# A change to a kernel

A Trainium2 kernel in Tile. Each change is traced through the code before it is run; then its result is given, and at the end why.

## The inputs

From the reference program:

~~~python
D_MODEL = 1024
BATCH = 1
SEQ = 512
DEPTH = 2
HEAD_DIM = 64
MIX_WIDTH = D_MODEL
ATT_Q_HEADS = (MIX_WIDTH // 2) // HEAD_DIM
ATT_KV_HEADS = 2
ATT_GROUP = ATT_Q_HEADS // ATT_KV_HEADS
ATT_WIDTH = ATT_Q_HEADS * HEAD_DIM
ATT_KV_WIDTH = ATT_KV_HEADS * HEAD_DIM
WINDOW = 128
BLOCK = 128
RWKV_HEADS = (MIX_WIDTH // 4) // HEAD_DIM
RWKV_WIDTH = RWKV_HEADS * HEAD_DIM
DECAY_LORA = 64
ICLR_LORA = 64
GATE_LORA = 128
RWKV_GN_EPS = 64e-5
CONV_WIDTH = MIX_WIDTH - ATT_WIDTH - RWKV_WIDTH
CONV_K = 3
ATT_PROJ_WIDTH = ATT_WIDTH + 2 * ATT_KV_WIDTH
RWKV_SIZES = (RWKV_WIDTH, RWKV_WIDTH, RWKV_WIDTH, DECAY_LORA, ICLR_LORA, GATE_LORA)
RWKV_PROJ_WIDTH = 3 * RWKV_WIDTH + DECAY_LORA + ICLR_LORA + GATE_LORA
CONV_PROJ_WIDTH = 3 * CONV_WIDTH
PROJ_WIDTH = ATT_PROJ_WIDTH + RWKV_PROJ_WIDTH + CONV_PROJ_WIDTH
D_FF = 2816
N_MOD = 9
EPS = 1e-6
kernel_name = "hymba_style_hybrid_swa_rwkv7_shortconv_macaron_adaln"
_drawn_inputs = setup_inputs
def setup_inputs(seed: int = 0) -> dict:
    key = jax.random.key(seed)
    ks = iter(jax.random.split(key, 32))
    nrm = lambda shape, s: jax.random.normal(next(ks), shape, jnp.float32) * s
    L, D = DEPTH, D_MODEL
    return {
        'x': nrm((BATCH, SEQ, D), 1.0),
        'c': nrm((BATCH, D), 1.0),
        'w_ada': nrm((L, D, N_MOD * D), 0.1 * D ** -0.5),
        'b_ada': nrm((L, N_MOD * D), 0.01),
        'g_ffn1': 1.0 + nrm((L, D), 0.05),
        'w_ffn1_in': nrm((L, D, 2 * D_FF), D ** -0.5),
        'w_ffn1_out': nrm((L, D_FF, D), D_FF ** -0.5),
        'g_mix': 1.0 + nrm((L, D), 0.05),
        'w_mix_in': nrm((L, D, PROJ_WIDTH), D ** -0.5),
        'w_mix_out': nrm((L, MIX_WIDTH, D), MIX_WIDTH ** -0.5),
        'att_q_gain': 1.0 + nrm((L, HEAD_DIM), 0.05),
        'att_k_gain': 1.0 + nrm((L, HEAD_DIM), 0.05),
        'att_sinks': nrm((L, ATT_Q_HEADS), 1.0),
        'rwkv_mu': jax.random.uniform(next(ks), (L, RWKV_PROJ_WIDTH), jnp.float32),
        'rwkv_w0': jax.random.uniform(next(ks), (L, RWKV_WIDTH), jnp.float32, -6.0, -1.0),
        'rwkv_w_w2': nrm((L, DECAY_LORA, RWKV_WIDTH), 0.1 * DECAY_LORA ** -0.5),
        'rwkv_a0': nrm((L, RWKV_WIDTH), 0.1),
        'rwkv_a_w2': nrm((L, ICLR_LORA, RWKV_WIDTH), 0.1 * ICLR_LORA ** -0.5),
        'rwkv_g_w2': nrm((L, GATE_LORA, RWKV_WIDTH), GATE_LORA ** -0.5),
        'rwkv_k_k': 1.0 + nrm((L, RWKV_WIDTH), 0.1),
        'rwkv_k_a': 1.0 + nrm((L, RWKV_WIDTH), 0.1),
        'rwkv_r_k': nrm((L, RWKV_HEADS, HEAD_DIM), 0.1),
        'rwkv_gn_w': 1.0 + nrm((L, RWKV_WIDTH), 0.05),
        'rwkv_gn_b': nrm((L, RWKV_WIDTH), 0.01),
        'conv_w': nrm((L, CONV_K, CONV_WIDTH), CONV_K ** -0.5),
        'g_ffn2': 1.0 + nrm((L, D), 0.05),
        'w_ffn2_in': nrm((L, D, 2 * D_FF), D ** -0.5),
        'w_ffn2_out': nrm((L, D_FF, D), D_FF ** -0.5),
    }
def setup_inputs(seed=0):
    import zlib
    import numpy as np
    out = dict(_drawn_inputs(seed))
    spreads = {}
    factors = {'att_q_gain': 6.777,
     'att_k_gain': 7.327,
     'att_sinks': 12.419,
     'rwkv_w_w2': 8.0,
     'rwkv_a0': 3.526,
     'rwkv_a_w2': 3.645,
     'rwkv_gn_w': 3.338,
     'rwkv_gn_b': 8.0}
    for name, (base, spread) in spreads.items():
        noise = np.random.default_rng([zlib.crc32(name.encode()), seed]).standard_normal(out[name].shape)
        drawn = base * np.exp(spread * noise) if base else spread * noise
        out[name] = __import__('jax').numpy.asarray(drawn.astype(out[name].dtype))
    for name, factor in factors.items():
        out[name] = (out[name] * factor).astype(out[name].dtype)
    return out
~~~

## The kernel

This version passes the check below. Parts that the changes do not touch are left out, as marked.

~~~python
import math
from contextlib import ExitStack, contextmanager, nullcontext
import concourse.bass as bass
import concourse.tile as tile
from concourse import mybir
from concourse._compat import with_exitstack
F32 = mybir.dt.float32
F32R = mybir.dt.float32r
I32 = mybir.dt.int32
AF = mybir.ActivationFunctionType
ALU = mybir.AluOpType
AXL = mybir.AxisListType
ORDER = mybir.DependencyInfo(mybir.DependencyClass.Sync, mybir.DependencyReason.DATA)
P = 128
D = 1024
T = 512
L = 2
KD = D // P
# ... lines 19 to 22 left out
NB = T // P
CH = 64
NC = T // CH
HB = math.exp(-0.5) / 2
BASE = 16
QE = False
TILES = ("key", "value", "q0", "q1", "q2", "q3", "lo", "k0", "r0", "v0", "c0", "u0", "o0", "k1", "r1", "v1", "gate", "c1", "u1", "o1")
STEPS = ("c0","w1","S00","x0","w1","C00","x1","c1","w1",4,"q0","q1",4,"q2","q3","D01","x2","x3","T0",4,"q4","q5","D02","x4","x5",4,"q6","q7",2,"T1",2,"u","D03","v","x6","x7","D11",2,"r","S10",1,"a0","a1","C10",1,"n0","n1","a2","l0","a3","l1","n2","n3",2,"S12","a4","l2","a5","l3",2,"C12","S13","n4","n5","a6","l4","a7","l5",2,"C13","n6","n7",1,"l6","l7",1)
PAD = 26
# ... lines 32 to 43 stand in the diff
    for name, w in spec:
        cols[name] = (n, n + w)
        n += w
    return cols, n
PAR, NPAR = _columns((
# ... lines 49 to 57 left out
def trunk_kernel(ctx, tc, ins, out, layers=L, phases=("ffn1", "mix", "ffn2")):
# ... lines 59 to 63 left out
    wp = ctx.enter_context(tc.tile_pool(name="wp", bufs=3))
# ... lines 65 to 69 left out
    dram = ctx.enter_context(tc.tile_pool(name="dram", bufs=1, space=bass.MemoryType.DRAM))
    tt, stt, ts = nc.vector.tensor_tensor, nc.vector.scalar_tensor_tensor, nc.vector.tensor_scalar
    act, mm = nc.scalar.activation, nc.tensor.matmul
    def E(name="e", dt=F32):
        return sp.tile([P, T], dt, name=name, tag="e", bufs=4)
    BANKS = ("mm", "r0", "r1", "x")
    turn = [0]
    def psum(shape, name, tag="x"):
        return ps.tile(shape, F32, name=name, tag=tag, bufs=2)
    def psmm(tags=("mm",)):
        turn[0] += 1
        return psum([P, T], "ps_mm", tags[turn[0] % len(tags)])
    def mm3(acc, w, k, x, sl, start, stop):
        wH, wL, xH, xL = w[0][:, k], w[1][:, k], x[0][:, sl], x[1][:, sl]
        mm(acc, wH, xH, start=start, stop=False)
        mm(acc, wH, xL, start=False, stop=False)
        mm(acc, wL, xH, start=False, stop=stop)
    def mm6(acc, w, k, x, start, stop):
        for n, (a, b) in enumerate(((0, 0), (0, 1), (1, 0))):
            for sl in HALVES:
                mm(acc[:, sl], w[a][:, k], x[b][:, sl], start=start and n == 0 and sl is HALVES[0], stop=stop and n == 2, skip_group_check=True)
    def split(hi, lo, src):
        nc.scalar.copy(hi, src)
        return nc.vector.tensor_sub(lo, src, hi.bitcast(F32))
# ... lines 94 to 97 left out
    HALVES = (slice(0, T // 2), slice(T // 2, T))
# ... lines 99 to 112 left out
    nc.scalar.copy(ones_r, ones_f)
    ones = ones_r.bitcast(F32)
# ... lines 115 to 137 left out
    def ada_dot(out_, w, crep):
        stt(w, w, 1.0, crep, ALU.mult, ALU.mult, accum_out=out_)
    silu_c = []
    def ada_plan(plan, bufs, crow):
# ... lines 142 to 151 left out
        def dot(p, behind=None):
            n = done[0]
            if n == len(last) or last[n][0] != p:
                return
            l, i, k = last[n][2]
            if (l, i) not in mod:
                mod[l, i] = const.tile([P, KD], F32, name=f"mod{l}_{i}")
            k0 = begun.setdefault((l, i), k)
            with tc.issue_after(behind.ins) if behind else nullcontext():
                ada_dot(mod[l, i][:, k : k + 1], rows[n], crow[0])
                if k == KD - 1 or n == len(last) - 1:
                    v = mod[l, i][:, k0 : k + 1]
                    tt(v, v, prm(l, "b_ada")[:, i * KD + k0 : i * KD + k + 1], ALU.add)
            done[0] += 1
            load(p)
        return load, dot
    def new_ss():
        return sp.tile([P, T], F32, name="ss", tag="ss")
    def add_ss(ss, i, sl=ALL):
        if ss is None:
            return
        if i == 0:
            act(ss[:, sl], h[0][:, sl], AF.Square)
        else:
            sq = square(i, sl)
            tt(ss[:, sl], ss[:, sl], sq, ALU.add)
    def square(i, sl):
        sq = E("sq")[:, sl]
        act(sq, h[i][:, sl], AF.Square)
        return sq
    def norm(l, g, ish, isc, ss, whole_=False):
        hn = [rows_of(k, ("hnH", "hnL")) for k in range(KD)]
        gm = small_.tile([P, KD], F32, name="gmod", tag="gmod")
# ... lines 185 to 194 stand in the diff
            rstd[sl.start] = r
        def spread(sl):
            r, pt = rstd[sl.start], psum([P, T // 2], "ps_rstd", "r0" if sl.start and not whole_ else "x")
            for b in range(2):
                mm(pt[:, b * P : (b + 1) * P], r[:, b : b + 1].to_broadcast([P, P]), cst("ident"), start=True, stop=True)
            rstd[sl.start] = pt
        queue = []
        def apply(sl, ks):
            for i in ks:
# ... lines 204 to 206 left out
                queue.append((i, sl, t, sh, act(a, t, AF.Identity, bias=sh)))
                if len(queue) > 1:
                    low()
        def low():
            i, sl, t, sh, a = queue.pop(0)
            return a, stt(hn[i][1][:, sl], t, sh, hn[i][0][:, sl].bitcast(F32), ALU.add, ALU.subtract)
        return hn, scale, stats, spread, apply, low
# ... lines 214 to 224 stand in the diff
    def behind_all(marks):
        with ExitStack() as stack:
            for m in marks:
                stack.enter_context(tc.issue_after(m.ins))
            yield
    def projector(srcs, hn, tags, pts=None, ahead=0, ready=None):
        ws, marks = ready or ([], ())
        def fetch(n):
            with behind_all(marks):
                ws.extend(load_w(s) for s in srcs[len(ws) : n])
        if pts is None:
            pts = [psum([P, T], "ps_mm", tag) for tag in ("mm", "mm", "r1")]
            first_, second_ = lead[0]
            lead[0] = HALVES
            for sl in (first_, second_):
                for k in range(KD):
                    for w, pt in zip(ws, pts):
                        mm3(pt[:, sl], w, k, hn[k], sl, k == 0 and sl is first_, k == KD - 1 and sl is second_)
                    yield
        else:
            ws.extend(None for _ in pts)
            fetch(len(pts) + 2)
        n0 = len(pts)
        fetch(n0 + ahead)
        yield from pts
# ... lines 250 to 256 stand in the diff
            yield pt
    def residual(pt, i, gate, ss, sl=ALL):
        done = stt(h[i][:, sl], pt, gate[:, i : i + 1], h[i][:, sl], ALU.mult, ALU.add)
        add_ss(ss, i, sl)
        return done
    def last_residual(pt, i, gate, ss, sl):
        residual(pt, i, gate, None, sl)
        return None if ss is None else square(i, sl)
    HAND = {mybir.EngineType.DVE, mybir.EngineType.Activation}
    def close(tiles, gate, ss, steps, raws):
        stats, spread, apply, low, ahead = steps
        lo_, hi_ = HALVES
        def run(pt, seq, sl, first, at=()):
            for n, (w, k, x) in enumerate(seq):
                mm3(pt, w, k, x, sl, first and n == 0, n == len(seq) - 1)
                for m, f in at:
                    if m == n:
                        f()
        def half(i, pt, sl):
            return last_residual(pt, i, gate, ss, sl)
        def into_ss(sq, sl):
            if sq is not None:
                tt(ss[:, sl], ss[:, sl], sq, ALU.add)
# ... lines 280 to 294 stand in the diff
            into_ss(sq, hi_)
            pt = bank()
# ... lines 297 to 304 stand in the diff
            ahead(3, raws[1])
            apply(hi_, range(4, KD))
            return low()
    def ffn(l, w_in, w_pair, w_s, hn, im, ss, upcoming, then, ready, first=None, late=None):
        H2 = T // 2
        NP = NF // 2
        NU = (NP + 1) // 2
        lo_, hi_ = HALVES
        with tc.tile_pool(name="act", bufs=1) as ap_:
            com = {n: tuple(ap_.tile([P, 4, H2], F32R, name=x, tag="com", bufs=8) for x in ("comH", "comL")) for n in ("P1", "P2", "T3", "T4")}
            ap_.tile([P, (512 - GAP) // 4], F32, name="gap", tag="gap")
            R = [ap_.tile([P, 2, 2, T], F32, name="raw", tag="raw", bufs=NU) for _ in range(NU)]
            spare = [R[-2][:, 0], R[-2][:, 1], R[-1][:, 0], R[-1][:, 1]]
            flat = lambda x: x.rearrange("p i t -> p (i t)")
            n_first = 4 if first else 2
            tiles = (t for t in projector([w_in[l, j, g] for j in range(2 * n_first) for g in range(2)], hn, BANKS[:3], first, 1, ready) if t is not None)
            waiting, done, after, low = [], [None], [None], [None]
            def queue_behind(*marks):
                return behind_all([m for m in marks if m])
            def hl(w):
                pair = tuple(wp.tile([P, KD, P], F32R, name=x, tag=x, bufs=4) for x in ("wH", "wL"))
                low[0] = split(*pair, w)
                return pair
            order = {}
            def raw(src, tag=None, name=None, after_=None):
                w = (ap_.tile if tag else wp.tile)([P, KD, P], F32, name=tag or "wraw", tag=tag or "wraw", bufs=1 if tag else 2)
                with queue_behind(after[0], order.get(after_)):
                    order[name] = nc.sync.dma_start(w, src)
                return w
            def corner(X):
                return tt(X[:, 0, hi_], X[:, 1, hi_], X[:, 0, hi_], ALU.subtract)
            sums = {}
            def whole(n):
                for m, k in enumerate((2 * n, 2 * n + 4)):
# ... lines 339 to 345 stand in the diff
                    x1, x2, y = spare[2 * n], spare[2 * n + 1], q[:, 2 * n : 2 * n + 2]
                    if name == "P1":
                        tt(y, x1[:, :, lo_], x1[:, :, hi_], ALU.subtract)
                    elif name == "P2":
                        stt(y, x2[:, :, hi_], -1.0, sums["P1"][:, 2 * n : 2 * n + 2], ALU.mult, ALU.subtract)
                    elif name == "T3":
                        tt(y, x2[:, :, hi_], x1[:, :, hi_], ALU.subtract)
                    else:
                        stt(y, y, -1.0, x2[:, :, lo_], ALU.mult, ALU.subtract)
                split(*com[name], q)
            P1, P2, T3, T4 = ([tuple(t[:, k] for t in com[n]) for k in range(4)] for n in ("P1", "P2", "T3", "T4"))
            B11, B21, B22 = ([tuple(t[:, sl] for t in hn[k0 + k]) for k in range(4)] for k0, sl in ((0, lo_), (4, lo_), (4, hi_)))
            def prod(pt, w, x, start, parts=(0, 1)):
                for i in parts:
                    for k in range(4):
                        wH, wL = (t[:, 4 * i + k] for t in w)
                        mm(pt[:, i], wH, x[k][0], start=start and i + k == 0, stop=False, skip_group_check=True)
                        mm(pt[:, i], wH, x[k][1], start=False, stop=False, skip_group_check=True)
                        last = mm(pt[:, i], wL, x[k][0], start=False, stop=k == 3, skip_group_check=True)
# ... lines 365 to 368 left out
            load_rows, dot_ = ada_plan(list(DOTS[l, im].items()), [flat(R[n // 2][:, n % 2]) for n in range(4, 4 + 8)], crow)
            def begin_rows():
                crow.append(ap_.tile([P, D], F32, name="crow", tag="crep", bufs=1))
                nc.sync.dma_start(crow[0], silu_c[0])
            def dots(behind, p):
                dot_(p, behind)
            def pair_in(p):
                load_rows(p)
                A = lambda g, kh: w_pair[l, p, g, kh]
                turns = ("r0", "r1") if p % 2 else ("r1", "r0")
                pD, pF, pG = (psum([P, 2, H2], n, t) for n, t in zip(("ps_d", "ps_f", "ps_g"), ("mm",) + turns))
# ... lines 380 to 382 left out
                S = raw(A(1, 0), ("sum0", "sum1")[p % 2], after_="a00")
# ... lines 384 to 386 left out
                prod(pF, S_, P1, True)
                up = half_("up")
                taken = nc.scalar.copy(up, pF)
                a00 = raw(A(0, 0), ("first", "third")[p % 2], "a00")
                prod(pD, hl(a00), B11, True)
                s1 = half_("s1") if alone else pG
                copied = nc.scalar.copy(s1, pD)
# ... lines 394 to 398 left out
                if alone:
                    a01 = raw(A(0, 1))
# ... lines 401 to 405 left out
                dots(done[0], p)
                with queue_behind(taken if alone else None):
                    second = hl(S)
                with queue_behind(front if alone else None):
                    middle = prod(pD, second, P2, False)
                s2 = half_("s2")
                order["s2"] = nc.scalar.copy(s2, pD)
# ... lines 413 to 415 left out
                else:
                    a01 = raw(A(0, 1))
# ... lines 418 to 424 left out
                dots(mark, p)
# ... lines 426 to 430 left out
                dots(mark, p)
                third = hl(a00)
                prod(pD, third, T3, False)
                mark = tt(up, pD, up, ALU.add)
                dots(mark, p)
                tt(X[:, :, hi_], up, s2, ALU.mult)
                mark = corner(X)
                dots(mark, p)
                def rest(between=None):
                    prod(pD, hl(raw(A(1, 1))), T4, False)
                    if between:
                        between()
                    return tt(X[:, :, lo_], gate, pD, ALU.mult)
                waiting.append(rest)
# ... lines 445 to 448 left out
            def sum_of(u):
                n, src = 4 * size[u], [w_s[l, 1, kh, :, tall[u]].rearrange("p k m c -> p (k m) c") for kh in range(2)]
                if u < 5:
                    S_[u] = ap_.tile([P, KD, P], F32, name="sum", tag=("sum1", "third", "crep", "first", "sum0")[u], bufs=1)
                else:
                    S_[u] = hnp.tile([P, 4, P], F32, name="rowk", tag="hn")
                queued(nc.sync, S_[u][:, :n], src[0])
                queued(nc.gpsimd, S_[u][:, :n], src[1], accum_op=ALU.add)
                ready_["S", u] = [S_[u][:, :n]]
            def out_product(rest):
# ... lines 459 to 504 left out
                            w = ap_.tile([P, KD, P], F32, name="sum", tag=("sum1", "third", "crep", "first", "sum0")[u], bufs=1)
# ... lines 506 to 517 left out
                def weights(name, u):
                    if name == "A3" and u > 1:
                        w = ap_.tile([P, 2, KD, P], F32R, name="wHL", tag="raw", bufs=NU)
                        pair = (w[:, 0], w[:, 1])
                    elif name == "A3":
                        pair = tuple(ap_.tile([P, KD, P], F32R, name=x, tag="com", bufs=8) for x in ("wH", "wL"))
                    else:
                        pair = tuple(wp.tile([P, KD, P], F32R, name=x, tag=x, bufs=4) for x in ("wH", "wL"))
                    at = 0
# ... lines 527 to 533 left out
                def parts(u):
                    return (R[u][:, : size[u], i, sl] for i in range(2) for sl in (lo_, hi_))
                def halves(name, u):
# ... lines 537 to 543 left out
                    src = {"a": a, "b": b, "c": c, "d": d}.get(name)
                    if src is None:
                        src = E("xsum").rearrange("p (i t) -> p i t", i=2)[:, : size[u]]
# ... lines 547 to 573 left out
                def run(q, us, ms):
                    pt, start = plan[q][2:4]
                    for m in ms:
                        for u in us:
                            (wH, wL), x = ready_[q, u]
                            for k in range(size[u]):
                                for n, (w, y) in enumerate(((wH, 0), (wH, 1), (wL, 0))):
                                    mm(pt[m // 2][:, m % 2], w[:, 4 * k + m], x[:, y, k], start=start and u + k + n + m % 2 == 0, stop=u == NU - 1 and n == 2, skip_group_check=True)
                def finish(q, ms):
                    pt = plan[q][2]
                    for half, sl, ends in plan[q][4]:
                        for m in ms:
                            i = 4 * half + m
                            marks[0] = stt(h[i][:, sl], pt[m // 2][:, m % 2], cg[:, i : i + 1], h[i][:, sl], ALU.mult, ALU.add)
                            if ends and ss is None:
                                queued(nc.sync, out[i, :, sl], h[i][:, sl])
                            elif ends:
                                add_ss(ss, i, sl)
# ... lines 592 to 595 left out
                rest(begin_loads)
                if ss is not None:
                    act(E("none")[:, :1], R[-1][:, 0, 0, :1], AF.Sqrt, bias=vals["eps"], scale=0.0)
                def unit(t):
                    q, u = units[t]
                    if q in (5, 6) and u >= NU - 2:
                        if u == NU - 1:
                            for g in range(2):
                                for m in (2 * g, 2 * g + 1):
                                    run(q, (NU - 2, NU - 1), (m,))
                                    if q == 6:
                                        yield m
                                if q == 5:
                                    nc.scalar.copy(pG[g], pD[g])
                    else:
                        run(q, (u,), range(4))
                        if q == 0 and u == NU - 1:
                            for g in range(2):
                                nc.scalar.copy(pG[g], pD[g])
                end = 6 * NU
                def step(t):
# ... lines 617 to 620 left out
                    if q == 4 and u:
                        a, d, b, c = parts(u - 1)
                        tt(b, a, b, ALU.subtract)
                    if q == 5 and not u:
                        a, d, b, c = parts(NU - 1)
# ... lines 626 to 630 left out
                if ss is None:
# ... lines 632 to 640 left out
                stats, spread, apply, low_, ahead = then()
                silu = im == 6
                def update(q, ms):
                    pt = plan[q][2]
                    half, sl, _ = plan[q][4][0]
                    for m in ms:
                        i = 4 * half + m
# ... lines 648 to 650 left out
                def total(sqs, sl):
                    for sq in sqs:
                        tt(ss[:, sl], ss[:, sl], sq, ALU.add)
# ... lines 654 to 656 left out
                with tc.manual_schedule(engines=HAND):
                    load("W", 1)
                    prepare(end - 2)
                    ahead(0, early[0], True)
                    prepare(end - 1)
                    ahead(1, early[1], True)
# ... lines 663 to 666 left out
                    sqs = squares(hi_, range(4))
                    total(sqs, hi_)
                    nothing(end)
                    ahead(2, early[2], True)
                    prepare(end + 1)
                    nothing(end + 1)
                    stats(hi_)
# ... lines 674 to 676 left out
                    spread(hi_)
                    prepare(end + 3)
                    nothing(end + 3)
                    nothing(end + 4)
                    apply(hi_, range(4))
                    for n, m in enumerate(unit(len(units) - 1)):
                        update(6, (m,))
# ... lines 684 to 691 stand in the diff
                    spread(lo_)
                    apply(lo_, range(KD))
                    ahead(3, early[3], True)
                    lead[0] = (hi_, lo_)
                    low_()
                    return ()
            when = dict(zip((9, 11, 12, 13, 14, 15) if first else range(6), (0, 1, "P1", "P2", "T3", "T4")))
            beside = lambda m: m in when and (combine if type(when[m]) is str else whole)(when[m])
            for p in range(NP):
                if p < n_first:
                    X = R[p // 2][:, p % 2]
                    for i in range(2):
                        j = 2 * p + i
                        pg = next(tiles)
                        beside(2 * j)
                        pu = next(tiles)
                        if j == 1 and not first:
                            load_rows(1)
# ... lines 710 to 715 stand in the diff
                            up = E("up")
                            tt(s, pg, rstd, ALU.mult)
                            act(s, s, AF.Silu, bias=bias[:, 2 * j : 2 * j + 1])
                            stt(up, pu, -1.0, rstd, ALU.mult, ALU.mult)
                            mark = stt(X[:, i], up, bias[:, 2 * j + 1 : 2 * j + 2], s, ALU.subtract, ALU.mult)
# ... lines 721 to 726 left out
                        if first:
                            for _ in range(5 - i if p == 1 else 3):
                                dots(mark, p)
# ... lines 730 to 736 left out
    def mix(l, hn, ss, mp, then, ready):
# ... lines 738 to 740 left out
        def pair(name):
# ... lines 742 to 752 left out
        def headsum(src, name, tag="x"):
            pt = psum([P, T], name, tag)
            mm(pt, cst("bones"), src, start=True, stop=True)
            return pt
        def behind(m, other):
            if other is not None:
                tc.add_manual_dep(m.ins, other.ins.name, ORDER, reason="neighbours on the array run together")
        chunks = lambda t: t.rearrange("p (c t) -> p c t", t=CH)
# ... lines 761 to 768 left out
        got = {}
        def shifted(pt, j, z):
            act(z, pt, AF.Copy, scale=got["om"][:, j : j + 1])
            got["moved"] = stt(z[:, 1:], pt[:, : T - 1], mu[:, j : j + 1], z[:, 1:], ALU.mult, ALU.add)
            return z
        def products():
            tiles = projector([wi[l, n] for n in range(20)], hn, ("mm",), ready=ready)
            later = []
            def tile_():
                pt = None
                while pt is None:
                    pt = next(tiles)
                    if pt is None:
# ... lines 782 to 792 left out
            got.update(om=om, w0h=w0h, a0h=a0h)
            qr = mp.tile([P, 4, T], F32, name="qr", tag="qr")
            rq = small("rq", NB * 8)
            got.update(qr=qr, rq=rq)
            sqs, yc, conv, seen = [], [], {}, set()
            into = {"r": r_, "k": k_, "v": v_}
            own = [U(1, n, [P, D]) for n in ("crow", "wada", "wada", "wada")]
# ... lines 800 to 805 stand in the diff
                kind, q = name[0], int(name[1]) if name[1:].isdigit() else None
                if name == "key":
                    sq = EA("ksq")
                    act(sq, pt, AF.Square)
                    kt = A("kt")
                    nc.scalar.copy(kt, pt)
                    got["kt"] = kt
                    def scale_key(sq, kt):
                        pk = headsum(sq, "ps_ks")
                        rk = EA("rk")
                        act(rk, pk, AF.Sqrt, bias=vals["eps"], scale=1.0 / CH)
                        nc.vector.reciprocal(rk, rk)
                        stt(kt, kt, gqk, rk, ALU.mult, ALU.mult)
                    later.append([2, lambda sq=sq, kt=kt: scale_key(sq, kt)])
                elif name == "value":
                    vr = EA("vr")
                    nc.scalar.copy(vr, pt)
                    yield
                    pv = psum([P, NB, P], "ps_vt")
                    for b in range(NB):
                        nc.tensor.transpose(pv[:, b], vr[:, b * P : (b + 1) * P], cst("ident"))
                    got["V"] = blocks(A("V"))
                    nc.scalar.copy(got["V"], pv)
                elif kind == "q":
                    nc.scalar.copy(qr[:, q], pt)
                    got["moved"] = lows[0]
# ... lines 832 to 837 stand in the diff
                            for i in range(4):
# ... lines 839 to 850 stand in the diff
                elif kind in into:
                    into[kind][q] = shifted(pt, {"r": 0, "k": 2, "v": 4}[kind] + q, S(q, kind))
                elif name == "gate":
                    gd = shifted(pt, 7, mp.tile([P, T], F32, name="gd", tag="gd"))
                    act(gd, gd, AF.Tanh, scale=0.5)
                    ts(gd, gd, 0.5, 0.5, ALU.mult, ALU.add)
                    got["gd"] = gd
                elif kind == "c":
                    cc = EA("conv_c")
                    nc.scalar.copy(cc, pt)
# ... lines 861 to 865 left out
                    ts(cv, u, cwp[:, 4 + q : 5 + q], None, ALU.mult)
                    stt(cv[:, 1:], u[:, : T - 1], cwp[:, 2 + q : 3 + q], cv[:, 1:], ALU.mult, ALU.add)
                    stt(cv[:, 2:], u[:, : T - 2], cwp[:, q : q + 1], cv[:, 2:], ALU.mult, ALU.add)
                    conv[q] = cv
                else:
# ... lines 871 to 878 stand in the diff
                    if seen >= {"lo", f"k{q}", f"r{q}", f"v{q}"}:
                        done.add(f"rwkv{q}")
            xs = [pair(f"y{k}") for k in range(6)]
            for k in (4, 5):
                split(*xs[k], yc[k - 4])
# ... lines 884 to 888 left out
            got["xs"] = xs
            for i in range(KD - 2):
                w = load_w(wo1[l, i, :, :6], 6)
                pt = psmm()
# ... lines 893 to 897 left out
            for i in (6, 7):
                hl = tuple(mp.tile([P, KD, P], F32R, name=x, tag="u0", bufs=4) for x in ("wH", "wL"))
                last.append((i, load_w(wo1[l, i], KD, None, hl), psmm()))
            got["last"] = last
            for i, w, pt in last:
                for n, k in enumerate((4, 0, 1, 2, 3, 5)):
# ... lines 904 to 906 left out
        def rwkv(q):
            R = f"r{q}"
            c1 = slice(q, q + 1)
            cw = slice(q * P, (q + 1) * P)
            lo = got["lo"]
            pw, pa = (psum([P, T], n, R) for n in ("ps_w", "ps_a"))
            with tc.manual_schedule(engines={mybir.EngineType.PE}):
                for sl in HALVES:
                    for pt, r in ((pw, rows[0]), (pa, rows[1])):
                        mm(pt[:, sl], lw[r, cw], lo[r, sl], start=True, stop=True, skip_group_check=True)
            yield 1.7
            kp = prm(l, "kk")[:, c1]
            sq = EQ(q, "kksq")
            act(sq, k_[q], AF.Square, scale=kp)
            d0 = EQ(q, "decay")
            act(d0, pw, AF.Tanh, bias=got["w0h"][:, c1], scale=0.5)
            act(d0, d0, AF.Exp, bias=vals["nhb"], scale=-HB)
            a_ = S(q, "a")
            act(a_, pa, AF.Tanh, bias=got["a0h"][:, c1], scale=0.5)
            pk = headsum(sq, "ps_kk", R)
# ... lines 927 to 938 left out
            nc.vector.reciprocal(iP, Pt)
            nc.vector.reciprocal(rn, rn)
# ... lines 941 to 951 left out
            tt(AR[:, 0, :, 1:], chunks(Pt)[:, :, : CH - 1], chunks(kk)[:, :, 1:], ALU.mult)
            nc.vector.tensor_copy(AR[:, 0, :, 0], chunks(kk)[:, :, 0])
# ... lines 954 to 956 left out
            tt(AR[:, 1], chunks(r_[q]), chunks(Pt), ALU.mult)
# ... lines 958 to 960 left out
            def pairs(src, name, other):
                M = U(q, name, [P, 2, NB, 2, CH])
                pts = [psum([P, NB, 2, CH], "ps_c", R) for _ in range(2)]
                with tc.manual_schedule(engines={mybir.EngineType.PE}):
                    for b in range(NB):
                        for e in range(2):
                            for c in range(2):
                                n = 2 * b + c
                                m = mm(pts[e][rows[c], b], src[rows[e], n * CH : (n + 1) * CH], AR[rows[e], :, n], start=True, stop=True)
# ... lines 970 to 983 left out
            for c in range(2):
                for m in range(NM):
                    n = (c * NM + m) * 2 * NB
                    p0 = c * CH + m * BASE
                    src = dl[p0 : p0 + BASE, :, m * BASE : (m + 1) * BASE]
                    nc.sync.dma_start(G[n : n + 2 * NB], src.rearrange("r n t -> n r t"))
# ... lines 990 to 1003 left out
            def tmajor(src, name):
                pt = psum([P, NB, P], name, R)
                for b in range(NB):
                    nc.tensor.transpose(pt[:, b], src[:, b * P : (b + 1) * P], cst("ident"))
                return pt
            def tcopy(src, name):
                t = blocks(S(q, name))
                nc.scalar.copy(t, tmajor(src, "ps_" + name))
                return t
            def alphas():
                pt = tmajor(AR[:, 0].rearrange("p c t -> p (c t)"), "ps_ta")
                for e in range(2):
                    nc.scalar.copy(AX[:, e, :, 0], pt[:, :, rows[e]])
# ... lines 1017 to 1024 left out
            px = psum([P, 2, NB, CH], "ps_xv", R)
# ... lines 1026 to 1029 left out
            nc.scalar.copy(AX[:, :, :, 1], px)
# ... lines 1031 to 1044 left out
            def each(name, lhs, rhs):
                pt = psum([P, 2, NB, CH], name, R)
# ... lines 1047 to 1063 left out
            for e in range(2):
                pt = psum([P, NB, P], "ps_w2", R)
# ... lines 1066 to 1070 left out
            GT = chunks(S(q, "GT"))
            N = chunks(S(q, "N"))
            pgs = [psum([P, 2, NB, CH], "ps_gn", R) for _ in range(2)]
# ... lines 1074 to 1083 left out
            for c, pg in enumerate(pgs):
# ... lines 1085 to 1091 left out
            pos = [psum([P, 2, NB, CH], "ps_o", R) for _ in range(2)]
            with tc.manual_schedule(engines={mybir.EngineType.PE}):
                for b in range(NB):
                    for c, e in ce:
                        m = mm(pos[c][rows[e], 0, b], Wn[rows[c], e, b, :CH], B_[rows[c], e, b, 1], start=True, stop=True)
                        behind(m, other)
                    for c, e in ce:
                        mm(pos[c][rows[e], 1, b], Wn[rows[c], e, b, CH:], B_[rows[c], e, b, 1], start=True, stop=False)
# ... lines 1100 to 1107 stand in the diff
                for e in range(2):
                    mm(pt[rows[e]], GT[rows[e], c], St[rows[e], c], start=True, stop=True)
                stt(St[:, c + 1], pt, pc[:, c : c + 1], N[:, c], ALU.mult, ALU.add)
                yield 0.6
            pt = psum([P, NC, CH], "ps_ys", R)
# ... lines 1113 to 1115 left out
            tt(chunks(y)[:, 1:], chunks(y)[:, 1:], pt[:, 1:], ALU.add)
            yield 1.2
            sq = EQ(q, "gnsq")
            act(sq, y, AF.Square)
            pv = headsum(sq, "ps_v", R)
            rs = EQ(q, "gnrs")
            act(rs, pv, AF.Sqrt, bias=vals["gneps"], scale=1.0 / CH)
            nc.vector.reciprocal(rs, rs)
# ... lines 1124 to 1126 left out
            if q == 0:
                got["gw"] = mp.tile([P, 2 * P], F32, name="gw", tag="lw")
                nc.sync.dma_start(got["gw"], ins["gw2"][l])
            while "gd" not in got:
                yield 0.0
            pg = psum([P, T], "ps_g", R)
            mm(pg, got["gw"][:, cw], got["gd"], start=True, stop=True)
# ... lines 1134 to 1136 left out
        def attention():
            kt, V, qr, rq = got["kt"], got["V"], got["qr"], got["rq"]
            snk = prm(l, "sinks").rearrange("p (i g) -> p g i", g=2)
            def scores(b):
# ... lines 1141 to 1145 left out
                for i0 in (0, 2):
                    pts = [psum([P, 2, 2, P], "ps_sc") for _ in range(2)]
                    with tc.manual_schedule(engines={mybir.EngineType.PE}):
                        for i in range(2):
                            for g, pt in enumerate(pts):
# ... lines 1151 to 1155 left out
                    for Sc, pt in zip(both, pts):
                        if b:
                            nc.scalar.copy(Sc[:, i0 : i0 + 2], pt[:, :, 0])
                        free[0] = nc.vector.copy_predicated(Sc[:, i0 : i0 + 2], rep("mq", 2).bitcast(I32), pt[:, :, 1])
                    yield 1.0
                for g, Sc in enumerate(both):
                    softmax(b, g, Sc)
                return both
            def softmax(b, g, Sc):
                rqb = rq.rearrange("p (b i g) -> p b g i", i=4, g=2)[:, b, g]
# ... lines 1166 to 1177 left out
                nc.vector.reciprocal(den, den)
                tt(Sc, Sc, den.unsqueeze(2).to_broadcast([P, 4, P]), ALU.mult)
            made, free = [None], [None]
            def turned(b, Sc):
                pt = psum([P, 4, P], "ps_pt")
# ... lines 1183 to 1185 left out
                for name, src in (("mc", b), ("mp", b - 1))[: 1 + (b > 0)]:
                    t = E("p" + name)
                    made[0] = tt(t.rearrange("p (i q) -> p i q", q=P), pt, rep(name, 4), ALU.mult)
                    both.append((t, src))
                return both
            for b in range(NB):
                qs = slice(b * P, (b + 1) * P)
                pm = []
                for Sc in (yield from scores(b)):
                    pm.append(turned(b, Sc))
                    yield 0.4
                po = psum([P, 4, P], "ps_av")
                for n in range(len(pm[0])):
                    for g in range(2):
                        t, src = pm[g][n]
                        m = mm(po[rows[g]].rearrange("p i q -> p (i q)"), V[:, src, rows[g]], t, start=n == 0, stop=n == len(pm[0]) - 1)
                        behind(m, made[0])
                free[0] = nc.scalar.copy(qr[:, :, qs], po)
# ... lines 1204 to 1209 left out
        def product_step():
# ... lines 1211 to 1213 left out
            if step is None:
# ... lines 1215 to 1239 left out
        steps = then()
        raws = mp.tile([P, 2, KD, P], F32, name="wraw", tag="qr")
# ... lines 1242 to 1251 left out
        seq = lambda w, ks: [(w, k, xs[k]) for k in ks]
        return close([(i, pt, seq(w, (6, 7)), seq(w, (4, 0, 1, 2, 3, 5, 6, 7))) for i, w, pt in got["last"]], cm, ss, steps, (None, None))
    what = {"ffn1": ("g1", 0), "mix": ("gm", 3), "ffn2": ("g2", 6)}
    seq = [(l, p) for l in range(layers) for p in phases]
# ... lines 1256 to 1264 left out
    def begin(pool):
# ... lines 1266 to 1268 left out
        col = {n: pool.tile([P, KD], F32, name=n, tag=n) for n in ("sum", "gb", "gm0", "sh0")}
        w4, wH, wL = (pool.tile([P, 4, KD, P], dt, name=n, tag=n) for n, dt in (("w4", F32), ("w4H", F32R), ("w4L", F32R)))
        src = ins["w1i"][0, :2].rearrange("j g p k c -> p (j g) k c")
# ... lines 1272 to 1292 left out
        def dots(i, m):
            for n in range(2):
                ada_dot(col["sum"][:, 2 * m + n : 2 * m + n + 1], wa[i, m][:, n], crep)
            made(i, m, col["sum"][:, 2 * m : 2 * m + 2])
# ... lines 1297 to 1308 left out
        def normed(what_, k):
            c = slice(k, k + 1)
            if what_ == "a":
                hn.append(rows_of(k, ("hnH", "hnL")))
# ... lines 1313 to 1319 left out
        pw = psum([P, T], "ps_warm", "r1")
# ... lines 1321 to 1325 left out
        crep = pool.tile([P, D], F32, name="crep", tag="crep")
        def c_row(hf):
            pt = psum([P, 4, P], "ps_crep")
            for k in range(4):
                mm(pt[:, k], cT[:, 4 * hf + k : 4 * hf + k + 1].to_broadcast([P, P]), cst("ident"), start=True, stop=True)
            act(crep[:, hf * 512 : hf * 512 + 512], pt.rearrange("p k n -> p (k n)"), AF.Silu)
        silu_c.append(dram.tile([P, D], F32, name="silu_c", tag="silu_c", bufs=1))
# ... lines 1333 to 1341 left out
        with tc.manual_schedule(engines=HAND | {mybir.EngineType.PE}):
            pss = psum([P, T], "ps_ss")
            sqs = {}
            def square_(k):
                sqs[k] = E("sq")
                act(sqs[k], h[k], AF.Square)
            def total(m):
                for c in range(4):
                    mm(pss[32 * c : 32 * c + 32], ones[:, :32], sqs[4 * m + c], start=m == 0, stop=m == 1, skip_group_check=True)
            def turned():
                x, pt = E("sst"), psum([P, NB], "ps_sst")
                nc.scalar.copy(x, pss)
# ... lines 1354 to 1357 left out
            pts = [psum([P, T], "ps_mm", tag) for tag in ("mm", "mm", "r1", "r0")]
            def spread():
                pt = psum([P, T], "ps_rstd", "r0")
                for b in range(NB):
                    mm(pt[:, b * P : (b + 1) * P], r[:, b : b + 1].to_broadcast([P, P]), cst("ident"), start=True, stop=True)
                nc.scalar.copy(rstd, pt)
            rstd = new_ss()
            groups = [(n, k) for m in range(4) for k in (2 * m, 2 * m + 1) for n in range(4)]
            def product():
                n, k = groups.pop(0)
                mm6(pts[n], (wH[:, n], wL[:, n]), k, xs[k], k == 0, k == KD - 1)
            for step in STEPS:
                if type(step) is int:
# ... lines 1371 to 1380 left out
                elif step[0] == "T":
                    total(int(step[1]))
                elif step == "u":
                    turned()
                elif step == "r":
                    spread()
                elif step[0] in "anl":
                    normed(step[0], int(step[1]))
                elif step == "v":
                    nc.vector.reciprocal(r, r)
                else:
                    {"S": sums, "C": columns, "D": dots}[step[0]](int(step[1]), int(step[2]))
        nc.sync.dma_start(silu_c[0], crep)
        pt = psum([P, T], "ps_brow")
# ... lines 1395 to 1400 left out
        nc.scalar.copy(brow, pt)
        pt = psum([P, 4], "ps_bias")
# ... lines 1403 to 1407 left out
    with tc.tile_pool(name="first", bufs=1) as fp:
        hn, first, late = begin(fp)
    ready = None
    for n, (l, p) in enumerate(seq):
        im = what[p][1]
        nss = new_ss() if n + 1 < len(seq) else None
        nxt, ws = [], []
        def then():
            if nss is None:
                return [lambda *_: None] * 5
            nhn, scale, *steps = normed(n + 1, nss)
# ... lines 1419 to 1425 stand in the diff
        else:
            w = "w1" if p == "ffn1" else "w2"
            marks = ffn(l, ins[w + "i"], ins[w + "p"], ins[w + "s"], hn, im, nss, first_weights(n + 1) if nss else (), then, ready, first, late if first else None)
        first = None
        hn, ready = (nxt[0], (ws, marks)) if nxt else (None, None)
def lay_out(i):
# ... lines 1432 to 1441 left out
    a["crep"] = c(np.broadcast_to(i["c"].reshape(1, D), (P, D)))
# ... lines 1443 to 1451 left out
    cols_ = {"key": np.r_[512:640], "value": np.r_[640:768], "lo": rw(6), "gate": rw(7)}
# ... lines 1453 to 1486 left out
def kernel(**inputs):
# ... lines 1488 to 1492 left out
    ins = {k[3:]: nc.dram_tensor(k, v.shape, mybir.dt.from_np(v.dtype), kind="ExternalInput").ap() for k, v in arrays.items()}
# ... lines 1494 to 1498 left out
~~~

## The check

Each version is built for the chip and then run in the instruction-level simulator with its race detector on. The run must end, and the outputs must be finite and agree with the reference within bounds. A version can fail by a data race, a semaphore race, a deadlock, NaN or inf, wrong values, a read of memory that it has not written, or a refusal by the build. The simulator fills memory that was never written with NaN and refuses most reads of bytes that still belong to an earlier tile. Tile gives a tile its slot at its first write; tiles of one tag take their slots in the order in which the code first writes them, while other ready work may be reordered; a deadlock over slots is found when the kernel is built.

## Change 1, to the kernel above

~~~diff
--- before.py
+++ after.py
@@ -32,12 +32,12 @@
 GAP = 448
 GROUPS = ((0, 12), (12, 22))
 DOTS = {
-    (0, 0): {1: (0, 1, 2, 3, 4, 5, 6, 7), 2: (0, 1, 2, 3, 0), 3: (1, 2, 3), 4: (0, 1, 2, 3, 1), 5: (4, 5, 6, 7), 6: (4, 5, 6, 7), 7: (4, 5, 6, 7), 8: (5, 6, 7, 5), 9: (6, 7, 6), 10: (7, 7)},
-    (0, 6): {2: (0, 1, 2, 3), 3: (4, 5, 6, 7), 4: (2, 3, 4, 5), 5: (6, 7, 2, 3), 6: (5, 6, 7, 4), 7: (5, 6, 7, 4), 8: (5, 6, 7, 5), 9: (6, 7, 6), 10: (7, 7)},
-    (1, 6): {2: (0, 1), 3: (4, 5), 4: (2, 3), 5: (6, 7)},
+    (0, 0): {1: (0, 1, 2, 3, 4, 5, 6, 7), 2: (0, 1, 2, 3, 0), 4: (0, 1, 2, 3), 5: (4, 5, 6, 7), 6: (4, 5, 6, 7), 7: (4, 5, 6, 7), 8: (5, 6, 7), 9: (6, 7), 10: (7,)},
+    (0, 6): {2: (0, 1, 2, 3), 3: (4, 5, 6, 7), 4: (2, 3, 4, 5), 5: (6, 7, 2, 3), 6: (5, 6, 7, 4), 7: (5, 6, 7, 4), 8: (5, 6, 7), 9: (6, 7), 10: (7,)},
+    (1, 6): {2: (0, 1), 3: (4, 5), 4: (2, 3), 5: (6,)},
 }
 DOTS[1, 0] = DOTS[0, 6]
-MIX_DOTS = ("q1", "q2", "q3", "lo", "k0", "r0")
+MIX_DOTS = ("q1", "q2", "q3", "q3", "q3", "sum", "sum", "root", "root", "lo", "lo", "k0", "r0")
 RWKV_WORK, ATT_WORK, FILL_WORK = 29.8, 15.2, 129.6
 def _columns(spec):
     cols, n = {}, 0
@@ -185,10 +185,12 @@
         rstd = {}
         def scale(ks=slice(0, KD)):
             stt(gm[:, ks], mod[l, isc][:, ks], 1.0, prm(l, g)[:, ks], ALU.add, ALU.mult)
-        def stats(sl):
+        def stats(sl, sq=None):
             pt = psum([P, 2], "ps_ss")
+            parts = [x for x in (ss[:, sl], sq) if x is not None]
             for b in range(2):
-                mm(pt[:, b : b + 1], ss[:, sl][:, b * P : (b + 1) * P], ones[:, :1], start=True, stop=True)
+                for x in parts:
+                    mm(pt[:, b : b + 1], x[:, b * P : (b + 1) * P], ones[:, :1], start=x is parts[0], stop=x is parts[-1])
             r = E("rstd")[:, :2]
             act(r, pt, AF.Sqrt, bias=vals["eps"], scale=1.0 / D)
             nc.vector.reciprocal(r, r)
@@ -214,11 +216,14 @@
     loads = []
     lows = [None]
     lead = [HALVES]
-    def load_w(src, n=KD, raw=None, pair=None, here=False):
+    def load_w(src, n=KD, raw=None, pair=None, here=False, parts=False):
         w = raw or wp.tile([P, KD, P], F32, name="wraw", tag="wraw", bufs=2)
         wH, wL = pair or (wp.tile([P, KD, P], F32R, name=x, tag=x, bufs=4) for x in ("wH", "wL"))
         if not here:
             loads.append(nc.sync.dma_start(w[:, :n], src))
+        if parts:
+            nc.scalar.copy(wH, w)
+            return wH, wL, lambda: nc.vector.tensor_sub(wL, w, wH.bitcast(F32))
         lows[0] = split(wH[:, :n], wL[:, :n], w[:, :n])
         return wH, wL
     @contextmanager
@@ -250,7 +255,7 @@
         for n in range(n0, len(srcs)):
             fetch(n + 1 + ahead)
             w = ws[n]
-            pt = psmm(tags)
+            pt = psum([P, T], "ps_mm", "r0") if n == n0 == 3 else psmm(tags)
             for k in range(KD):
                 mm6(pt, w, k, hn[k], k == 0, k == KD - 1)
                 yield
@@ -280,15 +285,18 @@
         def bank():
             return psmm(BANKS[1:3])[:, : T // 2]
         with tc.manual_schedule(engines=HAND):
-            for i, pt, rest, seq in tiles:
+            for n, (i, pt, rest, seq) in enumerate(tiles):
                 first = pt is None
                 pt = bank() if first else pt[:, : T // 2]
                 run(pt, rest, lo_, first)
-                into_ss(half(i, pt, lo_), lo_)
+                sq = half(i, pt, lo_)
+                if not n:
+                    into_ss(sq, lo_)
+                    low_part = ahead(2, raws[0], parts=True)
+            low_part()
             (i, _, _, seq), (i2, _, _, seq2) = tiles
             pt = bank()
-            run(pt, seq, hi_, True, ((4, lambda: stats(lo_)), (7, lambda: spread(lo_))))
-            ahead(2, raws[0])
+            run(pt, seq, hi_, True, ((4, lambda: stats(lo_, sq)), (7, lambda: spread(lo_))))
             apply(lo_, range(2))
             sq = half(i, pt, hi_)
             apply(lo_, range(2, 4))
@@ -297,8 +305,7 @@
             run(pt, seq2, hi_, True)
             sq = half(i2, pt, hi_)
             apply(lo_, range(4, 6))
-            into_ss(sq, hi_)
-            stats(hi_)
+            stats(hi_, sq)
             apply(lo_, range(6, KD))
             spread(hi_)
             apply(hi_, range(4))
@@ -339,7 +346,7 @@
                     for i in range(2):
                         tt(spare[2 * n + m][:, i], *(t.bitcast(F32) for t in hn[k + i]), ALU.add)
             def combine(name):
-                tags = {"P1": "first", "P2": "sum1", "T3": "first"} if first else {"P1": "crep", "P2": "sum1", "T3": "crep"}
+                tags = {"P1": "third", "P2": "sum1", "T3": "third"} if first else {"P1": "crep", "P2": "sum1", "T3": "crep"}
                 q = sums["P2"] if name == "T4" else ap_.tile([P, 4, H2], F32, name="q", tag=tags[name], bufs=1)
                 sums[name] = q
                 for n in range(2):
@@ -684,8 +691,8 @@
                         sqs = squares(lo_, (m,))
                         if n < 3:
                             apply(hi_, range(4 + n, 5 + n))
-                        total(sqs, lo_)
-                    stats(lo_)
+                            total(sqs, lo_)
+                    stats(lo_, sqs[0])
                     if silu:
                         act(E("none")[:, :1], vals["eps"], AF.Silu)
                     apply(hi_, range(7, KD))
@@ -710,6 +717,8 @@
                         if first and not crow:
                             begin_rows()
                             load_rows(0)
+                        if first and j == 6:
+                            load_rows(3)
                         s = E("silu")
                         if first and j < 2:
                             rstd, bias = late
@@ -800,6 +809,10 @@
             load_rows, dot = ada_plan([(n, (n % 3,)) for n in range(len(MIX_DOTS))], own[1:], own)
             nc.gpsimd.dma_start(own[0], silu_c[0])
             load_rows(1)
+            def dots(name):
+                for n, at in enumerate(MIX_DOTS):
+                    if at == name:
+                        dot(n, got["moved"])
             for name in TILES:
                 pt = yield from tile_()
                 seen.add(name)
@@ -832,6 +845,7 @@
                     sqs.append(E("qsq") if QE else S(q % 2, "qsq"))
                     act(sqs[-1], pt, AF.Square)
                     if len(sqs) == 4:
+                        dots("q3")
                         yield
                         pq = psum([P, T], "ps_q")
                         with tc.manual_schedule(engines={mybir.EngineType.PE}):
@@ -839,12 +853,15 @@
                                 mm(pq[32 * i : 32 * i + 32], cst("bones")[:, CH - 16 : CH + 16], sqs[i], start=True, stop=True)
                         qs = EA("qsum")
                         nc.scalar.copy(qs, pq)
+                        got["moved"] = lows[0]
+                        dots("sum")
                         yield
                         pq = psum([P, NB, P], "ps_qt")
                         for b in range(NB):
                             nc.tensor.transpose(pq[:, b], qs[:, b * P : (b + 1) * P], cst("ident"))
                         act(rq.rearrange("p (b i g) -> p b i g", i=4, g=2), pq.rearrange("p b (i g r) -> p b i g r", i=4, g=2)[:, :, :, :, 0], AF.Sqrt, bias=vals["eps64"])
-                        nc.vector.reciprocal(rq, rq)
+                        got["moved"] = nc.vector.reciprocal(rq, rq)
+                        dots("root")
                 elif name == "lo":
                     got["lo"] = shifted(pt, 6, S(1, "lo"))
                     act(got["lo"][:64], got["lo"][:64], AF.Tanh)
@@ -871,8 +888,8 @@
                     cv = conv[q]
                     tt(cv, pt, cv, ALU.mult)
                     yc.append(cv)
-                if name in MIX_DOTS:
-                    dot(MIX_DOTS.index(name), got["moved"])
+                if name != "q3":
+                    dots(name)
                 if seen >= {"key", "value", "q0", "q1", "q2", "q3"}:
                     done.add("att")
                 for q in range(2):
@@ -1100,8 +1117,8 @@
                     for c, e in ce:
                         mm(pos[c][rows[e], 1, b], vN[rows[c], b, rows[e]], K_[rows[c], e, b, 1], start=False, stop=True)
             for c, po in enumerate(pos):
+                nc.scalar.copy(chunks(y)[:, c::2], po[:, 1])
                 tt(chunks(RT)[:, c::2], po[:, 0], AR[:, 1, c::2], ALU.add)
-                nc.scalar.copy(chunks(y)[:, c::2], po[:, 1])
             yield 2.2
             for c in range(1, NC - 1):
                 pt = psum([P, CH], "ps_s", R)
@@ -1419,7 +1436,11 @@
             nxt.append(nhn)
             scale()
             srcs = first_weights(n + 1)
-            return steps + [lambda k, raw, here=False: ws.append(load_w(srcs[k], KD, raw, None, here))]
+            def ahead(k, raw, here=False, parts=False):
+                wH, wL, *low = load_w(srcs[k], KD, raw, None, here, parts)
+                ws.append((wH, wL))
+                return low[0] if low else None
+            return steps + [ahead]
         if p == "mix":
             with tc.tile_pool(name="mix", bufs=1) as mp:
                 marks = mix(l, hn, nss, mp, then, ready)
~~~

### Trace

1. The hunks in order.
 - `DOTS`/`MIX_DOTS`: moves modulation dot products between phases; touches the `R` row buffers and the mix's three `wada` rows.
 - `stats`: optional second operand `sq`, two accumulating matmuls per column of a `[P, 2]` PSUM tile, tag `x`.
 - `load_w`: `parts=True` splits the high copy (Scalar) from the low subtraction (Vector); tags `wraw`, `wH`, `wL`.
 - `projector`: the fourth tile takes tag `r0`.
 - `close`: `ahead(2, …)` moves into the tile loop; some sums move into `stats`.
 - `combine`: tag `third` for `first`.
 - last ffn unit: last `total` goes into `stats(lo_, sqs[0])`.
 - `load_rows(3)` at `j == 6`.
 - mix `dots(name)` at several points; the `po` reads swapped; `then` gets `def ahead`.

2. Dot counts. The plan is `list(DOTS[l, im].items())`, so keys are pairs and values are indices into eight buffers. Old: (0,0) 42, mix 6, (0,6) 33, (1,0) 33, mix 6, (1,6) 8 = 128. New: 8+5+4+4+4+4+3+2+1 = 35; 13; 30; 30; 13; 7 = 128. Sixteen modulation vectors times eight columns is 128, so the total agrees.

3. Are they early enough? Numbering from vector (0,2): ffn1 of layer 0 needs (0,2)–(0,4), 24 ≤ 35, and those 24 are over by pair 6. Mix 0 needs gate (0,5), 32 ≤ 35, and the next norm's (0,6),(0,7), 48 = 35+13, exactly. Ffn2 needs through (1,1), 72 ≤ 78, reached at pair 7 (48+24). Ffn1 of layer 1 needs 96 ≤ 108. Mix 1 needs 120 ≤ 121. The last ffn ends at 128. Every reader comes after its writer in the printed order.

4. Vectors split over two plans: 35 stops inside (0,6) at k=2. `n == len(last) - 1` adds the bias over `k0 : k + 1`, and `begun.setdefault` gives the start. In mix 1 the last dot is (1,8), k=0; the final ffn continues at k=1. The old split at 42 and 81 also fell inside vectors. Whether `begun` is per plan is in left-out lines, but 42 = 5·8+2 already demanded it.

5. Slots for calls: pair 1 of the first ffn makes 5+4 calls for 8 dots, pair 2 makes 6 for 5. Pair 3 has no key, so `last[n][0] != p` returns without loading. Does anything then fetch key 4? `load_rows(3)` at j=6 does, and `pair_in(4)` calls `load_rows(4)` too. Could `load_rows(3)` overwrite `spare` (buffers 4..7) before P2, T3 and T4 read it? Key 4 names only 0..3, R[2] and R[3]; the initial calls, `load_rows(1)` for key 2 and for three mix rows, fit a look-ahead of one key. The body of `load` is left out; the old code also ran `load(3)` in pair 3. Buffers 0..3 were last dotted in pair 2 and their X writes start in pair 4, buffer 0 being dotted first there. Closed on the printed lines.

6. Mix dots. Names run q1, q2, q3×3, sum×2, root×2, lo×2, k0, r0; the trips follow that order: q1 and q2 by `if name != "q3": dots(name)`, then the three inner calls inside q3, then lo, k0, r0. Dot 12 stays at r0, so the `U(1, …)` buffers are held no longer than before. `n % 3` over 13 reuses each row only after its dot; Tile orders the DMA write after that read. `got["moved"]` is `lows[0]`, a Vector subtraction, or the reciprocal: all traced earlier than the dots behind them, so the `issue_after` edges make no cycle.

7. `stats`. For b=0: ss with start=True, stop=False; sq with start=False, stop=True. Then b=1 starts and, as the Trainium skill's PSUM page states, clears the written-bits of the whole bank, but not the data. Column 0 is finished by then, so its value stays. Both operands are `[P, 256]`: `square` returns `E("sq")[:, sl]`, and `squares` feeds the same kind to `total`. Both are fp32 in SBUF, legal for TensorE. With `sq` absent, one matmul has both flags, as before.

8. `close` by hand. Trip 0 (i=6): residual, square, added to ss, then `ahead(2)`. Trip 1 (i=7): residual, square kept in `sq`. `run(… (4, lambda: stats(lo_, sq)))` calls the lambda inside `run`, before `sq = half(i, pt, hi_)` rebinds it, so the late binding sees i=7's lo square. In the hi half, the unchanged `into_ss(sq, hi_)` adds i=6, and `stats(hi_, sq)` takes i=7. No square is dropped or doubled. In the ffn, n=0..2 pass `total`, n=3 goes to `stats(lo_, sqs[0])`: four as before.

9. Can slots block under manual order? Scalar: sq6, wH copy, sq7. Vector: residual6, sum, residual7, wL subtraction. The copy needs the weight DMA, whose `wraw` slot was freed by earlier splits; the subtraction needs the copy. No `wL` is first written between. Tag `e`, four slots: at the ffn end the live ones are queued t6, sq3, rstd and the Silu dummy; the dummy frees at once and sq3 frees after PE, which depends only on earlier Scalar and Vector work. No circle.

10. `load_w(parts)` returns a triple; `wH, wL, *low` takes it, or a pair with `low` empty. The lambda writes all of `wL` before a matmul reads it, and the `ws` order stays 0, 1, 2, 3. The mix is never the last phase, so `low_part` is a function.

11. `projector`: `n == n0 == 3` holds for mix and later ffns; the begin path has n0=4. Tag `r0` has two slots; the earlier `ps_rstd` on hi holds at most one until its `apply`, and the fourth tile frees when consumed. `rwkv(0)` takes `r0` afterwards. The shifted `turn` only alternates tags.

12. `combine`: "third" holds `[P, 4, 256]`, 4 KiB per partition, equal to the raw `[P, 8, 128]`. P1 is read by P2 before T3 claims the slot, and pair 4 uses "first" and "sum0", so "third" is next wanted in pair 5.

13. The swapped `po` reads: Scalar reads `po[:, 1]`, Vector `po[:, 0]`, in one bank. The Trainium skill's PSUM page says two engines there collide, reads included; Tile's same-bank dependency within one tensor orders them. Could y's first write now wait on a slot that the `tt` frees? y is made by `S` and AR by `U`, whose tags differ, so y's slot cannot be AR's.

14. Forecast: no fault follows from the printed lines. The riskiest new access is `stats(lo_, sq)` with its accumulation and late-bound square, closed by the immediate `f()` in `run` and the start/stop flags. A remaining doubt is the unseen `load` body behind `load_rows(3)`.

Verdict before the run: it passes the check (chance of passing: 85 in 100).

### Result

The version passed the check. It also gave the right result on a Trainium2 chip.

## Why change 1 passed

A near version read memory that it had not written, or went out of bounds:

~~~text
RuntimeError: Attempt to read data for sbuf tensor mod0_7_4953 (id: 568) accessed memory that's partially uninitialized
~~~

From that version to this one:

~~~diff
--- before.py
+++ after.py
@@ -33,7 +33,7 @@
 GROUPS = ((0, 12), (12, 22))
 DOTS = {
-    (0, 0): {1: (0, 1, 2, 3, 4, 5, 6, 7), 2: (0, 1, 2, 3, 0), 4: (1, 2, 3), 5: (4, 5, 6, 7), 6: (4, 5, 6, 7), 7: (4, 5, 6, 7), 8: (5, 6, 7), 9: (6, 7), 10: (7,)},
+    (0, 0): {1: (0, 1, 2, 3, 4, 5, 6, 7), 2: (0, 1, 2, 3, 0), 4: (0, 1, 2, 3), 5: (4, 5, 6, 7), 6: (4, 5, 6, 7), 7: (4, 5, 6, 7), 8: (5, 6, 7), 9: (6, 7), 10: (7,)},
     (0, 6): {2: (0, 1, 2, 3), 3: (4, 5, 6, 7), 4: (2, 3, 4, 5), 5: (6, 7, 2, 3), 6: (5, 6, 7, 4), 7: (5, 6, 7, 4), 8: (5, 6, 7), 9: (6, 7), 10: (7,)},
-    (1, 6): {2: (0, 1), 3: (4, 5), 4: (2, 3)},
+    (1, 6): {2: (0, 1), 3: (4, 5), 4: (2, 3), 5: (6,)},
 }
 DOTS[1, 0] = DOTS[0, 6]
~~~

The easiest break was the count of modulation dot products, because each consumer needs whole vectors by a fixed phase. Layer 0's first ffn starts at vector 2: the counts sum to 128, which is 16 vectors of 8 columns. The norm built inside the first mix reads `mod[l, isc][:, ks]` for vector 7 over all eight columns, so 6 vectors, 48 dots, must be traced before it. The passing tables give 35 in `DOTS[0, 0]` plus 13 in `MIX_DOTS`, which is 48 with nothing spare. The line that keeps it is key `4: (0, 1, 2, 3)`.

The near version had `4: (1, 2, 3)`: 34 + 13 = 47. Vector 7 then had seven of eight columns written when `scale()` read it. That is the message: `mod0_7_4953` "accessed memory that's partially uninitialized". Its whole total was also 126, two short of 128, since `(1, 6)` had 6 dots rather than 7; the run stopped before that mattered.

The rule, that memory never written may as a rule not be read, comes from the check and the message.

The trace in hindsight. The forecast was right. Step 3 decided it: "48 = 35+13, exactly" is the margin that the near version missed by one. Recounted, 35 + 13 + 30 + 30 + 13 + 7 = 128, and 72, 96 and 120 stand against 78, 108 and 121.

Step 6 is false in "`got["moved"]` is `lows[0]`, a Vector subtraction, or the reciprocal": for the four dots at `lo`, `lo`, `k0` and `r0` it is the `stt` in `shifted`. That too is traced before them, so the finding holds.

Step 5 rested on the left-out body of `load`, and step 4 on the left-out `begun`. The pass settles both for this plan in the simulator, and the chip gave the right result.

To carry over. When work is moved between phases of a schedule table, add up the items done before each consumer and compare with what that consumer reads, not only the overall total.
